# A change to a kernel

A Trainium2 kernel in Tile. Each change is traced through the code before it is run; then its result is given, and at the end why.

## The inputs

From the reference program:

~~~python
D_MODEL = 1024
BATCH = 1
SEQ = 256
DEPTH = 1
HEAD_DIM = 64
N_HEADS_A = 8
DILATED_PATTERNS = ((128, 1), (512, 4), (2048, 16))
N_HEADS_B = 4
DIFF_V_DIM = 2 * HEAD_DIM
WIDTH_A = N_HEADS_A * HEAD_DIM
WIDTH_B = N_HEADS_B * DIFF_V_DIM
N_ALIBI_HEADS = N_HEADS_A + N_HEADS_B
ALIBI_IDX_A = (0, 1, 3, 4, 6, 7, 9, 10)
ALIBI_IDX_B = (2, 5, 8, 11)
IN_SIZES = (WIDTH_A, WIDTH_A, WIDTH_A,
            N_HEADS_B * 2 * HEAD_DIM, N_HEADS_B * 2 * HEAD_DIM, WIDTH_B,
            D_MODEL, D_MODEL)
IN_TOTAL = sum(IN_SIZES)
Q_BLOCK = 128
MASK_VALUE = -1e30
N_EXPERTS = 32
TOP_K = 4
D_EXPERT = D_MODEL
SWIGLU_ALPHA = 1.702
SWIGLU_LIMIT = 7.0
MOE_BLOCK = 256
LN_EPS = 1e-5
SUBLN_EPS = 1e-5
DEEPNORM_ALPHA = (2.0 * DEPTH) ** 0.25
DEEPNORM_BETA = (8.0 * DEPTH) ** -0.25
kernel_name = "hybrid_dilated_diffattn_moe_encoder"
_drawn_inputs = setup_inputs
def setup_inputs(seed: int = 0) -> dict:
    key = jax.random.key(seed)
    ks = jax.random.split(key, 24)
    f32 = jnp.float32
    def nrm(k, shape, scale):
        return jax.random.normal(k, shape, f32) * scale
    col_scale = np.ones((IN_TOTAL,), np.float32)
    offs = np.concatenate([[0], np.cumsum(IN_SIZES)])
    col_scale[offs[2]:offs[3]] = DEEPNORM_BETA
    col_scale[offs[5]:offs[6]] = DEEPNORM_BETA
    return {
        "x": jax.random.normal(ks[0], (BATCH, SEQ, D_MODEL), f32),
        "w_in": nrm(ks[1], (DEPTH, D_MODEL, IN_TOTAL), D_MODEL ** -0.5) * jnp.asarray(col_scale),
        "b_in": nrm(ks[2], (DEPTH, IN_TOTAL), 0.01),
        "lambda_q1": nrm(ks[3], (DEPTH, HEAD_DIM), 0.1),
        "lambda_k1": nrm(ks[4], (DEPTH, HEAD_DIM), 0.1),
        "lambda_q2": nrm(ks[5], (DEPTH, HEAD_DIM), 0.1),
        "lambda_k2": nrm(ks[6], (DEPTH, HEAD_DIM), 0.1),
        "subln_g": 1.0 + nrm(ks[7], (DEPTH, DIFF_V_DIM), 0.02),
        "w_proj_a": nrm(ks[8], (DEPTH, WIDTH_A, D_MODEL), WIDTH_A ** -0.5),
        "w_proj_b": nrm(ks[9], (DEPTH, WIDTH_B, D_MODEL), WIDTH_B ** -0.5),
        "w_out": nrm(ks[10], (DEPTH, D_MODEL, D_MODEL), D_MODEL ** -0.5 * DEEPNORM_BETA),
        "b_out": nrm(ks[11], (DEPTH, D_MODEL), 0.01),
        "ln1_g": 1.0 + nrm(ks[12], (DEPTH, D_MODEL), 0.02),
        "ln1_b": nrm(ks[13], (DEPTH, D_MODEL), 0.02),
        "w_router": nrm(ks[14], (DEPTH, D_MODEL, N_EXPERTS), D_MODEL ** -0.5),
        "b_router": nrm(ks[15], (DEPTH, N_EXPERTS), 0.01),
        "w_up": nrm(ks[16], (DEPTH, N_EXPERTS, D_MODEL, 2 * D_EXPERT), D_MODEL ** -0.5),
        "b_up": nrm(ks[17], (DEPTH, N_EXPERTS, 2 * D_EXPERT), 0.01),
        "w_down": nrm(ks[18], (DEPTH, N_EXPERTS, D_EXPERT, D_MODEL), D_EXPERT ** -0.5 * DEEPNORM_BETA),
        "b_down": nrm(ks[19], (DEPTH, N_EXPERTS, D_MODEL), 0.01),
        "ln2_g": 1.0 + nrm(ks[20], (DEPTH, D_MODEL), 0.02),
        "ln2_b": nrm(ks[21], (DEPTH, D_MODEL), 0.02),
    }
def setup_inputs(seed=0):
    import zlib
    import numpy as np
    out = dict(_drawn_inputs(seed))
    spreads = {}
    factors = {'lambda_q1': 4.454,
     'lambda_k1': 3.542,
     'lambda_q2': 41.794,
     'subln_g': 6.367,
     'b_out': 4.079,
     'b_router': 4.124,
     'b_up': 8.0,
     'b_down': 8.0,
     'ln2_g': 8.695,
     'ln2_b': 8.113}
    for name, (base, spread) in spreads.items():
        noise = np.random.default_rng([zlib.crc32(name.encode()), seed]).standard_normal(out[name].shape)
        drawn = base * np.exp(spread * noise) if base else spread * noise
        out[name] = __import__('jax').numpy.asarray(drawn.astype(out[name].dtype))
    for name, factor in factors.items():
        out[name] = (out[name] * factor).astype(out[name].dtype)
    return out
~~~

## The kernel

This version passes the check below. Parts that the changes do not touch are left out, as marked.

~~~python
import math
from contextlib import ExitStack
import numpy as np
import concourse.bass as bass
import concourse.tile as tile
from concourse import mybir
from concourse._compat import with_exitstack
F32 = mybir.dt.float32
F32R = mybir.dt.float32r
BF16 = mybir.dt.bfloat16
I32 = mybir.dt.int32
AF = mybir.ActivationFunctionType
ALU = mybir.AluOpType
PSUM = bass.MemoryType.PSUM
DRAM = bass.MemoryType.DRAM
P = 128
D = 1024
T = 256
NT = T // P
KD = D // P
NE = 32
TOPK = 4
CAP = 64
HD = 64
FE = 1024
ALPHA = 2.0 ** 0.25
LAM0 = 0.8 - 0.6 * math.exp(0.0)
EPS = 1e-5
LIMIT = 7.0
SWA = 1.702
BIG = 3.0e38
SLOPES = (2.0 ** (-8.0 * np.arange(1, 13) / 12.0)).astype(np.float32)
IDX_A = (0, 1, 3, 4, 6, 7, 9, 10)
IDX_B = (2, 5, 8, 11)
C_ID, C_TRI, C_IO, C_DIST, C_NLC = 0, 128, 256, 384, 896
C_SEL = 1408
C_ALL = 1440
def constants():
    c = np.zeros((P, C_ALL), np.float32)
    p = np.arange(P)
    c[:, C_ID:C_ID + P] = np.eye(P)
    c[:, C_TRI:C_TRI + P] = (p[:, None] < p[None, :])
    c[:, C_IO:C_IO + P] = (p % CAP + 1)[None, :]
    c[:, C_SEL:] = (p[:, None] % NE == np.arange(NE)[None, :])
    t = np.arange(T)
    d = np.abs(t[:, None] - t[None, :])
    n = (d <= 64).astype(int) + (d % 4 == 0) + (d % 16 == 0)
    nlc = np.where(n > 0, -np.log(np.maximum(n, 1)), 1e30)
    for tt in range(NT):
        c[:, C_DIST + tt * T:C_DIST + (tt + 1) * T] = d[tt * P:(tt + 1) * P]
        c[:, C_NLC + tt * T:C_NLC + (tt + 1) * T] = nlc[tt * P:(tt + 1) * P]
    return c
def bcast(ap, n, inner):
    return bass.AP(tensor=ap.tensor, offset=ap.offset, ap=[[0, n], [1, inner]])
@with_exitstack
def encoder(ctx, tc, x, xt, w_mix, b_in, lam, b_out, ln1b, cols, b_r, w_ex, b_up, b_dn,
            cst, out):
    nc = tc.nc
    V, S, G, PE = nc.vector, nc.scalar, nc.gpsimd, nc.tensor
    big = ctx.enter_context(tc.tile_pool(name="big", bufs=1))
    const = ctx.enter_context(tc.tile_pool(name="const", bufs=1))
    small = ctx.enter_context(tc.tile_pool(name="small", bufs=2))
    moe = ctx.enter_context(tc.tile_pool(name="moe", bufs=1))
    SLOTS = ("a0", "qa", "qb", "tab", "v", "pt", "p", "gbc", "oa", "ob", "ga", "bup", "gb", "s0", "s1", "s2", "w0", "w1",
             "x0", "x1")
    def slot(n, dt=F32):
        return big.tile([P, 2048], dt, name=f"r_{n}", tag=f"r_{n}")
    def part(t, lo, n, a):
        return t[:, lo:lo + n].rearrange("p (a b) -> p a b", a=a)
    ident = const.tile([P, P], F32, name="ident")
    io1 = const.tile([P, P], F32, name="io1")
    ones = const.tile([P, P], F32, name="ones")
    V.memset(ones, 1.0)
    epsc = const.tile([P, 1], F32, name="epsc")
    V.memset(epsc, EPS)
    sel = const.tile([3 * NE, NE], BF16, name="sel")
    bupp = const.tile([3 * NE, 2 * FE], BF16, name="bupp")
    x1 = const.tile([P, NT, D], F32, name="x1")
    posm = const.tile([P, NT, NE], F32, name="posm")
    gat = const.tile([P, NT, NE], F32, name="gat")
    gatT = const.tile([NE + 1, NT, P], F32, name="gatT")
    cnti = const.tile([P, NE + 1], I32, name="cnti")
    here = {}
    stream = [("g", 0), ("u", 0)]
    for e in range(NE):
        stream += [(("g", e + 1), ("d", e), ("u", e + 1)), (("d", e),)][e == NE - 1]
    stream = [(b, e, m) for b, e in stream for m in range(4)]
    def load():
        n = len(here)
        b, e, m = stream[n]
        r = slot(SLOTS[n % len(SLOTS)])
        here[b, e, m] = part(r, 0, 2048, 2)
        c = 1024 if n == len(stream) - 1 else 2048
        for i in range(0, 2048, c):
            nc.sync.dma_start(r[:, i:i + c], w_ex[e, 4 * "gud".index(b) + m, :, i:i + c])
    def weights(b, e):
        while (b, e, 3) not in here:
            load()
        return lambda k: here[b, e, k // 2][:, k % 2]
    with ExitStack() as c1:
        c1.enter_context(tc.manual_schedule())
        psm = c1.enter_context(tc.tile_pool(name="psm", bufs=4, space=PSUM))
        pss = c1.enter_context(tc.tile_pool(name="pss", bufs=1, space=PSUM))
        pst = c1.enter_context(tc.tile_pool(name="pst", bufs=2, space=PSUM))
        xraw = x1.rearrange("p a (c t) -> p (a c) t", t=T)
        xtv = xt.rearrange("(k p) t -> p k t", p=P)
        sl = [slot(n) for n in ("s0", "s1", "s2")]
        slabs = {}
        def load_slab(n, c=2048):
            slabs[n] = sl[n % 3]
            for i in range(0, 2048, c):
                nc.sync.dma_start(slabs[n][:, i:i + c], w_mix[n, :, i:i + c])
# ... lines 113 to 117 left out
        bcol = const.tile([P, 73], F32, name="bcol")
        S.dma_start(bcol, cols[:, 0:73])
        load_slab(1)
        v = part(slot("v"), 0, 2048, NT)
        tb = slot("tab")
        dist, nlc, vbc = (part(tb, a, b, NT) for a, b in ((0, 512), (512, 512), (1024, 1024)))
        nc.sync.dma_start(vbc[:, 0], bcast(b_in[1024:1536], P, 512))
        load_slab(2)
        xs2 = [part(slot(n, F32R), 0, 2048, 4) for n in ("x0", "x1")]
        xhl = [xs2[k // 4][:, k % 4] for k in range(KD)]
        nbq = const.tile([P, 41], F32, name="nbq")
        V.tensor_scalar(nbq, bcol[:, :41], -0.125, None, op0=ALU.mult)
        g08 = const.tile([P, 1], F32, name="g08")
        V.tensor_scalar(g08, bcol[:, 40:41], 1.0 - LAM0, None, op0=ALU.mult)
        ws = [slot("w0", F32R), slot("w1", F32R)]
        pieces_in = {}
        def split(n):
# ... lines 135 to 148 left out
        def at(n, f, *a):
            hooks.setdefault(n, []).append((f, a))
        def next_piece(n):
            for f, a in hooks.pop(n - 1, ()):
                f(*a)
            if n + 3 < 28 * 4:
                split(n + 3)
            return pieces_in.pop(n)
# ... lines 157 to 169 left out
        def products_t(os, n, data, ks, last):
            for i, k in enumerate(ks):
                w = next_piece(n + i)
                for tt in range(NT):
                    h, l = data(k, tt)
                    PE.matmul(os[tt], h, w[:, :512], start=k == 0, stop=False)
                    PE.matmul(os[tt], h, w[:, 512:], start=False, stop=False)
                    PE.matmul(os[tt], l, w[:, :512], start=False, stop=k == last)
        def products_q(o, w, i, tt):
            for a in range(2):
                k = 2 * i + a
                (h, l), wh, wl = merged(k, tt), w[:, a * 256:(a + 1) * 256], w[:, 512 + a * 256:512 + (a + 1) * 256]
                PE.matmul(o, h, wh, start=k == 0, stop=False)
                PE.matmul(o, h, wl, start=False, stop=False)
                PE.matmul(o, l, wh, start=False, stop=k == KD - 1)
        def banks():
            return [psm.tile([P, 512], F32, name="pt", tag="mm") for _ in range(2)]
        qk = [part(slot(n), 0, 2048, 8) for n in ("qa", "qb")]
        gates = [part(slot(n), 0, 2048, NT) for n in ("ga", "gb")]
        gbc = slot("gbc")
        def x_of(k, tt):
            return xhl[k][:, tt * P:(tt + 1) * P], xhl[k][:, T + tt * P:T + (tt + 1) * P]
        def unit(n):
            b, c, u = n // 6, n // 2 % 3, n % 2
            pt = banks()
            if n >= 12 or c == 0:
                products_t(pt, 4 * n, x_of, range(KD), KD - 1)
            else:
                products_f(pt, 4 * n)
            for i in range(2):
                if n >= 12:
                    f = (n - 12) * 256
                    g = gates[f // 1024][:, i, f % 1024:f % 1024 + 512]
                    V.tensor_add(g, pt[i], gbc[:, f:f + 512])
                    if n >= 16:
                        S.activation(g, g, AF.Sigmoid)
                elif c == 0:
                    V.tensor_add(v[:, i, b * 512:b * 512 + 512], pt[i], vbc[:, b])
                else:
                    f = 12 * b + 4 * (c - 1) + 2 * u + i
                    o = qk[b][:, 4 * (c - 1) + 2 * u + i]
                    S.activation(o, pt[i][:, :T], AF.Identity, bias=(bcol if c == 2 else nbq)[:, f:f + 1], scale=1.0)
                    V.tensor_add(o, pt[i][:, T:], o)
        rp, rt = slot("p"), slot("pt")
        ps_ = [part(rp, i * 512, 512, NT) for i in range(4)]
        pTs = [part(rt, i * 512, 512, NT) for i in range(2)]
        tabs_ = [part(rt, 1024 + i * 512, 512, NT) for i in range(2)]
        count = {}
        def turn(name, ts):
            count[name] = count.get(name, -1) + 1
            return ts[count[name] % len(ts)]
        oT = [part(slot(n, F32R), 0, 2048, 8) for n in ("oa", "ob")]
        ob = moe.tile([P, 4, T], F32, name="ob", tag="y")
        def table(head, masked):
            t = turn("tab", tabs_)
            if masked:
                S.activation(t, dist, AF.Copy, scale=float(SLOPES[head]))
                G.tensor_add(t, t, nlc)
            else:
                S.activation(t, dist, AF.Copy, scale=float(SLOPES[head]))
            return t
        def softmaxes(b, c, tabs):
            sc = pss.tile([P, 2, NT, T], F32, name="sc")
# ... lines 233 to 236 left out
            nm = small.tile([P, 4], F32, name="nm")
            z = small.tile([P, 4], F32, name="z")
            ps = []
            for j in range(2):
                p = turn("p", ps_)
                for tt in range(NT):
                    i = 2 * j + tt
                    s = moe.tile([P, T], F32, name="s", tag=("gc", "sg", "at", "y2")[i])
# ... lines 245 to 248 left out
            rz = small.tile([P, 4], F32, name="rz")
            V.reciprocal(rz, z)
            held[b, c] = ps, rz
        held = {}
        def transposed(p, e):
            tp = pst.tile([P, NT, T], F32, name="pt", tag="tp")
            for st in range(NT):
                for tt in range(NT):
                    PE.transpose(tp[:, st, tt * P:(tt + 1) * P], p[:, tt, st * P:(st + 1) * P], ident)
            t = turn("pT", pTs)
            (S.copy if e is S else V.tensor_copy)(t, tp)
            return t
        def scaled_a(hp):
            ps, rz = held[0, hp]
            for j in range(2):
                V.tensor_scalar(ps[j][:, 0], ps[j][:, 0], rz[:, 2 * j:2 * j + 1], None, op0=ALU.mult)
                S.activation(ps[j][:, 1], ps[j][:, 1], AF.Copy, scale=rz[:, 2 * j + 1:2 * j + 2])
        def turned_a(hp):
            held[0, hp] = [transposed(p, e) for p, e in zip(held[0, hp][0], (S, V))]
        def values_a(hp):
            pts = held.pop((0, hp))
            pv = psm.tile([P, 512], F32, name="pv", tag="mm")[:, :T]
            for st in range(NT):
                for j in range(2):
                    c = (2 * hp + j) * HD
                    PE.matmul(pv[j * HD:(j + 1) * HD], v[:, st, c:c + HD], pts[j][:, st], start=st == 0,
                              stop=st == NT - 1)
            S.copy(oT[0][:, hp], pv)
            V.tensor_sub(oT[0][:, 4 + hp], pv, oT[0][:, hp].bitcast(F32))
        def scaled_b(h):
            (p1, p2), rz = held[1, h]
            nl2 = small.tile([P, 2], F32, name="nl2")
            V.tensor_scalar(nl2, rz[:, 2:4], nlam, None, op0=ALU.mult)
            for tt in range(NT):
                S.activation(p2[:, tt], p2[:, tt], AF.Copy, scale=nl2[:, tt:tt + 1])
                V.scalar_tensor_tensor(p1[:, tt], p1[:, tt], rz[:, tt:tt + 1], p2[:, tt], op0=ALU.mult, op1=ALU.add)
        def turned_b(h):
            held[1, h] = transposed(held[1, h][0][0], S)
        def values_b(h):
            dT = held.pop((1, h))
            pv = psm.tile([P, 512], F32, name="pv", tag="mm")[:, :T]
            c = 512 + h * P
            for st in range(NT):
                PE.matmul(pv, v[:, st, c:c + P], dT[:, st], start=st == 0, stop=st == NT - 1)
            S.copy(ob[:, h], pv)
        def squares_b():
            sq = part(rp, 0, 1024, 4)
            ms = pst.tile([P, 512], F32, name="pt", tag="tp")
            for h in range(4):
                S.activation(sq[:, h], ob[:, h], AF.Square)
                for tt in range(NT):
                    i = 2 * h + tt
                    PE.matmul(ms[:, i:i + 1], sq[:, h, tt * P:(tt + 1) * P], ones[:, 0:1], start=True, stop=True)
            S.activation(rq, ms[:, 0:8], AF.Sqrt, bias=epsc, scale=1.0 / P)
            V.reciprocal(rq, rq)
        def subln_b():
            rb = pss.tile([P, 8, P], F32, name="sc")
            for i in range(8):
                PE.matmul(rb[:, i], rq[:, i:i + 1].to_broadcast([P, P]), ident, start=True, stop=True)
            for h in range(4):
                V.scalar_tensor_tensor(ob[:, h], ob[:, h], g08, rb[:, 2 * h:2 * h + 2].rearrange("p a b -> p (a b)"),
                                       op0=ALU.mult, op1=ALU.mult)
            S.copy(oT[1][:, 0:4], ob)
            V.tensor_sub(oT[1][:, 4:8], ob, oT[1][:, 0:4].bitcast(F32))
        rq = small.tile([P, 8], F32, name="rq")
        lamt = moe.tile([P, 4, HD], F32, name="lamt", tag="oh", bufs=2)
        wr = moe.tile([P, KD, NE], F32, name="wr", tag="ot", bufs=2)
        trif = moe.tile([P, P], F32, name="trif", tag="ot", bufs=2)
        brr = small.tile([1, NE], F32, name="brr")
        def small_loads():
            nc.sync.dma_start(tb[:, 0:1024], cst[:, C_DIST:C_DIST + 1024])
            nc.sync.dma_start(ident, cst[:, C_ID:C_ID + P])
            nc.sync.dma_start(vbc[:, 1], bcast(b_in[2560:3072], P, 512))
            nc.sync.dma_start(lamt.rearrange("p a b -> p (a b)"), bcast(lam, P, 4 * HD))
        def more_loads():
            nc.sync.dma_start(wr.rearrange("p a b -> p (a b)"), cols[:, 73:73 + KD * NE])
            nc.sync.dma_start(brr, b_r[None, :])
            nc.sync.dma_start(trif, cst[:, C_TRI:C_TRI + P])
            nc.sync.dma_start(io1, cst[:, C_IO:C_IO + P])
            nc.sync.dma_start(sums, cst[:, C_SEL:])
            nc.sync.dma_start(bo, bcast(b_out, P, D))
        def x_loads():
            for tt in range(NT):
                nc.sync.dma_start(xs[:, tt], x[tt * P:(tt + 1) * P])
            nc.sync.dma_start(gbc, bcast(b_in[3072:5120], P, 2048))
        def lambdas():
            lp = moe.tile([P, 2, HD], F32, name="lp", tag="og")
            V.tensor_mul(lp, lamt[:, 0:2], lamt[:, 2:4])
            ls = small.tile([P, 2], F32, name="ls")
            V.tensor_reduce(ls, lp, axis=mybir.AxisListType.X, op=ALU.add)
            le = small.tile([P, 2], F32, name="le")
            S.activation(le, ls, AF.Exp)
            V.tensor_sub(nlam, le[:, 1:2], le[:, 0:1])
            V.tensor_scalar(nlam, nlam, -LAM0, None, op0=ALU.add)
        bup = slot("bup")[:3 * NE]
        def bias_loads():
            for i in range(3):
                nc.sync.dma_start(bup[i * NE:(i + 1) * NE], b_up)
        def bias_part(m):
            c = slice(m * 256, (m + 1) * 256)
            if m < 3:
                q = slice(m * NE, (m + 1) * NE)
                G.tensor_copy(sel[q], ident[q, q])
            G.tensor_copy(bupp[:, c], bup[:, c])
            G.tensor_sub(bup[:, c], bup[:, c], bupp[:, c])
            for i in range(1, 3):
                q = slice(i * NE, (i + 1) * NE)
                G.tensor_copy(bupp[q, c], bup[q, c])
            q = slice(2 * NE, 3 * NE)
            G.tensor_sub(bup[q, c], bup[q, c], bupp[q, c])
            G.tensor_copy(bupp[q, c], bup[q, c])
        xs = x1
        bo = moe.tile([P, D], F32, name="bo", tag="xe0")
        def residual_in(tt):
            V.scalar_tensor_tensor(xs[:, tt], xs[:, tt], ALPHA, bo, op0=ALU.mult, op1=ALU.add)
        def gate_sigmoids():
            S.activation(gates[0], gates[0], AF.Sigmoid)
        wrg = const.tile([P, KD, NE], F32, name="wrg")
        sums = const.tile([P, NE], F32, name="sums")
        lgb = const.tile([1, NE], F32, name="lgb")
        csm = const.tile([P, NE], F32, name="csm")
        lgbb = const.tile([P, NE], F32, name="lgbb")
        ones16 = const.tile([P, P], BF16, name="ones16")
        tri16 = const.tile([P, P], BF16, name="tri16")
        def router_parts():
            G.tensor_copy(ones16, ones)
            G.tensor_copy(tri16, trif)
            V.tensor_mul(wrg, wr, bcol[:, 41:49, None].to_broadcast([P, KD, NE]))
            pl = pst.tile([P, 512], F32, name="pt", tag="tp")
            PE.matmul(pl[:, 128:384], ones, wrg.rearrange("p a b -> p (a b)"), start=True, stop=True)
            V.tensor_reduce(csm, pl[:, 128:384].rearrange("p (a b) -> p b a", a=KD), axis=mybir.AxisListType.X, op=ALU.add)
            V.tensor_scalar(csm, csm, -1.0 / D, None, op0=ALU.mult)
            V.tensor_add(wrg, wrg, csm[:, None].to_broadcast([P, KD, NE]))
            for k in range(KD):
                PE.matmul(pl[:1, :NE], bcol[:, 49 + k:50 + k], wr[:, k], start=k == 0, stop=k == KD - 1)
            V.tensor_add(lgb, pl[:1, :NE], brr)
            PE.matmul(pl[:, 64:64 + NE], ones[0:1], lgb, start=True, stop=True)
            V.tensor_copy(lgbb, pl[:, 64:64 + NE])
        nlam = const.tile([P, 1], F32, name="nlam")
        def x_parts(k):
            q, xr = slice(k % 4, k % 4 + 2), xraw[:, k:k + 2]
            S.copy(xs2[k // 4][:, q, :T], xr)
            V.tensor_sub(xs2[k // 4][:, q, T:], xr, xs2[k // 4][:, q, :T].bitcast(F32))
        dummy = small.tile([P, 1], F32, name="dummy")
        tables = {}
        def tables_a(hp):
            tables[0, hp] = [table(IDX_A[2 * hp + j], True) for j in range(2)]
        def table_b(h):
            tables[1, h] = [table(IDX_B[h], False)] * 2
        def scores(b, c):
            softmaxes(b, c, tables.pop((b, c)))
        x_parts(0)
        split(0)
        split(1)
        x_parts(2)
        split(2)
        at(0, x_parts, 4)
        at(1, x_parts, 6)
        at(1, small_loads)
        at(5, more_loads)
        at(9, load)
        at(13, x_loads)
        at(20, lambdas)
        for i in range(4):
            for n, f in ((17, tables_a), (21, lambda i: scores(0, i)), (24, scaled_a), (26, turned_a), (28, values_a)):
                at(n + 5 * i, f, i)
            for n, f in ((43, table_b), (45, lambda i: scores(1, i)), (48, scaled_b), (50, turned_b), (52, values_b)):
                at(n + 5 * i, f, i)
        at(39, load)
        at(34, bias_loads)
        for i in range(8):
            at(46 + 7 * i, bias_part, i)
        for n in (63, 64, 69, 70, 75, 82, 93, 95, 97, 99, 101):
            at(n, load)
        at(69, squares_b)
        at(71, subln_b)
# ... lines 425 to 428 left out
        for n in range(20):
            if n < 12 and n % 6 > 1 or n % 2 == 0:
                unit(n)
        mh, ml = (part(slot(n, F32R), 0, 2048, KD) for n in ("x0", "x1"))
        def merged(k, tt):
            return mh[:, k, tt * P:(tt + 1) * P], ml[:, k, tt * P:(tt + 1) * P]
        def merge(h, br):
            pt = banks()
            products_t(pt, 80 + 8 * h + 4 * br, lambda k, tt: (oT[br][:, k, tt * P:(tt + 1) * P],
                                                              oT[br][:, 4 + k, tt * P:(tt + 1) * P]), range(4), 3)
            for tt in range(NT):
                c = slice(h * 512, (h + 1) * 512)
                g = gates[br][:, tt, c]
                V.tensor_mul(g, pt[tt], g)
                if br:
                    V.tensor_add(g, g, gates[0][:, tt, c])
        def merged_turned(h, tts):
            for tt in tts:
                tp = pst.tile([P, 4, P], F32, name="pt", tag="tp")
                for k in range(4):
                    PE.transpose(tp[:, k], gates[1][:, tt, (4 * h + k) * P:(4 * h + k + 1) * P], ident)
                o = slice(4 * h, 4 * h + 4), slice(tt * P, (tt + 1) * P)
                S.copy(mh[:, o[0], o[1]], tp)
                V.tensor_sub(ml[:, o[0], o[1]], tp, mh[:, o[0], o[1]].bitcast(F32))
        at(81, lambda: S.activation(dummy, gates[1][:, 1, 1023:1024], AF.Sqrt))
        at(90, merged_turned, 0, (0, 1))
        at(97, merged_turned, 1, (0,))
        at(98, merged_turned, 1, (1,))
        for h in range(2):
            for br in range(2):
                merge(h, br)
        st = const.tile([P, NT, 4, 6], F32, name="st")
        lgq = pss.tile([P, NT, 512], F32, name="lgq", tag="sc")
        lgp = lgq[:, :, P:P + NE]
        lq = const.tile([P, NT, P], F32, name="lq")
        def turned_x(u, tt, xT):
            tp = pst.tile([P, 2, P], F32, name="pt", tag="tp")
            for j in range(2):
                PE.transpose(tp[:, j], xs[:, tt, (2 * u + j) * P:(2 * u + j + 1) * P], ident)
            S.copy(xT[:, tt], tp)
        def logits(u, tt, xT):
            for j in range(2):
                k = 2 * u + j
                g = slice(k % 4 * NE, (k % 4 + 1) * NE)
                if u < 3:
                    PE.matmul(lgq[g, tt, :P], wrg[:, k], xT[:, tt, j], start=k < 4, stop=k >= 2)
                else:
                    PE.matmul(lgp[:, tt], xT[:, tt, j], wrg[:, k], start=False, stop=j == 1)
        def summed(u, tt, py):
            xq = xs[:, tt, u * 256:(u + 1) * 256]
            V.tensor_add(xq, py[tt], xq)
            V.bn_stats(st[:, tt, u], xq)
        mv = small.tile([P, NT, 2], F32, name="mv")
        rs = small.tile([P, NT], F32, name="rs")
        ri = small.tile([P, NT], F32, name="ri")
        nmr = small.tile([P, NT], F32, name="nmr")
        lg = const.tile([P, NT, NE], F32, name="lg")
        top = const.tile([P, NT, 8], F32, name="top")
        nv1 = small.tile([P, NT], F32, name="nv1")
        rep = const.tile([P, NT, NE], F32, name="rep")
        ex = const.tile([P, NT, NE], F32, name="ex")
        s16 = const.tile([P, NT, NE], BF16, name="s16")
        zs = small.tile([P, NT], F32, name="zs")
        V.memset(top, BIG)
        def stats(tt):
            V.bn_aggr(mv[:, tt], st[:, tt].rearrange("p a b -> p (a b)"))
            S.activation(rs[:, tt:tt + 1], mv[:, tt, 1:2], AF.Sqrt, bias=epsc, scale=1.0)
            V.reciprocal(ri[:, tt:tt + 1], rs[:, tt:tt + 1])
        def normed(tt):
            t = slice(tt, tt + 1)
            V.scalar_tensor_tensor(nmr[:, t], mv[:, tt, 0:1], -1.0, ri[:, t], op0=ALU.mult, op1=ALU.mult)
            for q in range(2):
                c = slice(q * 512, (q + 1) * 512)
                S.activation(x1[:, tt, c], xs[:, tt, c], AF.Identity, bias=nmr[:, t], scale=ri[:, t])
        def largest(tt):
            V.scalar_tensor_tensor(lg[:, tt], lgp[:, tt], ri[:, tt:tt + 1], lgbb, op0=ALU.mult, op1=ALU.add)
            t8 = small.tile([P, 8], F32, name="t8")
            V.max(t8, lg[:, tt])
            V.tensor_copy(top[:, tt, :TOPK], t8[:, :TOPK])
            V.match_replace(rep[:, tt], top[:, tt], lg[:, tt], -BIG)
            V.tensor_scalar(s16[:, tt], rep[:, tt], -1e38, None, op0=ALU.is_lt)
        xTs = [moe.tile([P, NT, 2, P], F32, name="xT", tag=t) for t in ("gc", "sg", "at", "y2")]
        def both(f, u):
            for tt in range(NT):
                f(u, tt, xTs[u])
        def logit_sums():
            for tt in range(NT):
                PE.matmul(lgp[:, tt], lq[:, tt], sums, start=True, stop=False)
# ... lines 517 to 520 left out
        py = banks()
# ... lines 522 to 525 left out
        py = banks()
# ... lines 527 to 530 left out
        for tt in range(NT):
            summed(2, tt, [p[:, :256] for p in py])
        py = [p[:, :256] for p in banks()]
        pieces = [next_piece(108 + i) for i in range(4)]
        def quarter(tt, i):
            products_q(py[tt], pieces[i], i, tt)
# ... lines 537 to 541 left out
        for tt in range(NT):
# ... lines 543 to 561 left out
        rk = pst.tile([P, 512], F32, name="pt", tag="tp")
        for tt in range(NT):
# ... lines 564 to 571 left out
    def onehot(pos):
        oh = moe.tile([P, NT, 2, CAP], F32, name="oh", tag="oh", bufs=2)
        sh = [P, NT, 2, CAP]
        V.tensor_tensor(oh, io1[:, :].rearrange("p (a b) -> p a b", a=2)[:, None].to_broadcast(sh),
                        pos[:, :, :, None].to_broadcast(sh), op=ALU.is_equal)
        return oh
    def gather_half(ps, oh, xe, h, tag="m"):
        px = ps.tile([P, 4, P], F32, name="px", tag=tag)
        for k in range(4):
            for tt in range(NT):
                PE.matmul(px[:, k], x1[:, tt, (4 * h + k) * P:(4 * h + k + 1) * P],
                          oh[:, tt].rearrange("p a b -> p (a b)"), start=tt == 0, stop=tt == NT - 1)
        for k in range(4):
            f = 41 + 4 * h + k
            S.activation(xe[:, 4 * h + k], px[:, k], AF.Identity, bias=bcol[:, f + 8:f + 9], scale=bcol[:, f:f + 1])
    def gates_of(ps, oh, i, g):
        sh = [P, NT, 2, CAP]
        og = moe.tile([P, NT, 2, CAP], F32, name="og", tag="og")
        V.tensor_mul(og, oh[:, :, i:i + 1].to_broadcast(sh), g[:, :, None, None].to_broadcast(sh))
        po = ps.tile([P, NT, P], F32, name="po", tag="m")
        for tt in range(NT):
            PE.transpose(po[:, tt], og[:, tt].rearrange("p a b -> p (a b)"), ident)
        ot = moe.tile([P, NT, P], F32, name="ot", tag="ot", bufs=2)
        V.tensor_copy(ot, po)
        return ot
    def up(ps, tag, xe, i, w, bias, o, hooks=()):
        pu = ps.tile([P, 512], F32, name="p" + tag)
        hooks = dict(hooks)
        for h in range(2):
            bias(pu[h * CAP:(h + 1) * CAP], o + h * 512)
        for k in range(KD):
            for h in range(2):
                PE.matmul(pu[h * CAP:(h + 1) * CAP], xe[:, k, i * CAP:(i + 1) * CAP],
                          w(k)[:, h * 512:(h + 1) * 512], start=False, stop=k == KD - 1)
            if k in hooks:
                hooks[k]()
        return pu
    def gate(pg):
        gc = moe.tile([P, 512], F32, name="gc", tag="gc")
        V.tensor_scalar(gc, pg, LIMIT, None, op0=ALU.min)
        sg = moe.tile([P, 512], F32, name="sg", tag="sg")
        S.activation(sg, gc, AF.Sigmoid, scale=SWA)
        V.tensor_mul(sg, sg, gc)
        return sg
    def glu(pu, sg):
        uc = moe.tile([P, 512], F32, name="uc", tag="gc")
        V.tensor_scalar(uc, pu, LIMIT, -LIMIT, op0=ALU.min, op1=ALU.max)
        V.scalar_tensor_tensor(uc, uc, 1.0, sg, op0=ALU.add, op1=ALU.mult)
        return uc
    def turned(ps, a):
        pa = ps.tile([P, 4, P], F32, name="pa", tag="m")
        for j in range(4):
            PE.transpose(pa[:, j], a[:, j * P:(j + 1) * P], ident)
        at = moe.tile([P, 4, P], F32, name="at", tag="at")
        S.copy(at, pa)
        return at
    def down(ps, at, w):
        pd = ps.tile([P, 512], F32, name="pd")
        for k in range(KD):
            for dh in range(2):
                PE.matmul(pd[dh * CAP:(dh + 1) * CAP], at[:, k % 4, k // 4 * CAP:(k // 4 + 1) * CAP],
                          w(k)[:, dh * 512:(dh + 1) * 512], start=k == 0, stop=k == KD - 1)
        y = moe.tile([P, 512], F32, name="y2", tag="y2")
        S.copy(y, pd)
        return y
    def routed(o, tt, dh, ot, y, start, stop):
        q = slice(dh * CAP, (dh + 1) * CAP)
        PE.matmul(o, ot[q, tt], y[q], start=start, stop=stop)
    with ExitStack() as c2:
        acc_ps = c2.enter_context(tc.tile_pool(name="acc_ps", bufs=1, space=PSUM, reuse_waits="tile"))
        ps = c2.enter_context(tc.tile_pool(name="ps", bufs=1, space=PSUM, reuse_waits="tile"))
        acc = [[acc_ps.tile([P, 512], F32, name=f"acc{tt}{dh}") for dh in range(2)] for tt in range(NT)]
        ordered = ExitStack()
        ordered.enter_context(tc.manual_schedule())
        def softmax4():
            for tt in range(NT):
                S.activation(ex[:, tt], lg[:, tt], AF.Exp, bias=nv1[:, tt:tt + 1], scale=1.0)
            V.tensor_mul(ex, ex, s16)
            V.tensor_reduce(zs, ex, axis=mybir.AxisListType.X, op=ALU.add)
            S.activation(dummy, zs[:, 0:1], AF.Sigmoid)
            V.reciprocal(zs, zs)
            V.tensor_mul(gat, ex, zs[:, :, None].to_broadcast([P, NT, NE]))
        def counts():
            ct = ps.tile([P, NE], F32, name="ct", tag="m")
            for tt in range(NT):
                PE.matmul(ct, ones16, s16[:, tt], start=tt == 0, stop=tt == NT - 1)
            cnt = const.tile([P, NE + 1], F32, name="cnt")
            V.tensor_copy(cnt[:, :NE], ct)
            V.tensor_reduce(cnt[:, NE:], cnt[:, :NE], axis=mybir.AxisListType.X, op=ALU.max)
            V.tensor_copy(cnti, cnt)
        bdn = moe.tile([NE + 1, D], F32, name="bdn", tag="y")
        V.memset(gatT[NE:NE + 1], ALPHA)
        def down_biases():
            gt = ps.tile([P, T], F32, name="gt", tag="m")
            for tt in range(NT):
                PE.transpose(gt[:NE, tt * P:(tt + 1) * P], gat[:, tt], ident)
            V.tensor_copy(gatT[:NE], gt[:NE].rearrange("e (a b) -> e a b", a=NT))
            for tt in range(NT):
                for dh in range(2):
                    PE.matmul(acc[tt][dh], gatT[:, tt], bdn[:, dh * 512:(dh + 1) * 512], start=False, stop=False)
        def spread(c, m):
            pr = ps.tile([P, 512], F32, name="pr", tag="m")
            for k in range(4):
                PE.matmul(pr[:, k * P:(k + 1) * P], bcol[:, c + k:c + k + 1].to_broadcast([P, P]), m, start=True, stop=True)
            return pr
        def residual(dh):
            ai = moe.tile([P, P], F32, name="ai", tag="og")
            V.tensor_scalar(ai, ident, ALPHA, None, op0=ALU.mult)
            pr = spread(41 + 4 * dh, ai)
            xg = moe.tile([P, NT, 512], F32, name="xg", tag="y")
            for tt in range(NT):
                V.tensor_mul(xg[:, tt], x1[:, tt, dh * 512:(dh + 1) * 512], pr)
                PE.matmul(acc[tt][dh], ident, xg[:, tt], start=False, stop=False)
        def bias_of(e):
            def bias(o, c):
                PE.matmul(o, sel[:, e:e + 1].to_broadcast([3 * NE, CAP]), bupp[:, c:c + 512], start=True, stop=False)
            return bias
        xes, ohs, ots, ys, acts = {}, {}, {}, {}, {}
        def prepare(q):
            ohs[q] = onehot(posm[:, :, 2 * q:2 * q + 2])
            xes[q] = moe.tile([P, KD, P], F32, name="xe", tag=f"xe{q % 2}")
        def gate_of(e, hooks=()):
            acts[e] = gate(up(ps, "g", xes[e // 2], e % 2, weights("g", e), bias_of(e), 0, hooks))
        def up_of(e, hooks=()):
            acts[e] = glu(up(ps, "u", xes[e // 2], e % 2, weights("u", e), bias_of(e), FE, hooks), acts[e])
        def turn_of(e):
            acts[e] = turned(ps, acts[e])
        def down_of(e):
            ys[e] = down(ps, acts.pop(e), weights("d", e))
        def gates_for(e):
            ots[e] = gates_of(ps, ohs[e // 2], e % 2, gat[:, :, e])
        def combine(e):
            ot, y = ots.pop(e), ys.pop(e)
            for tt in range(NT):
                for dh in range(2):
                    routed(acc[tt][dh], tt, dh, ot, y, e == 0, e == NE - 1)
        prepare(0)
        for h in range(2):
            gather_half(ps, ohs[0], xes[0], h, ("m", "pd")[h])
        softmax4()
        S.dma_start(bdn[:NE], b_dn)
        S.dma_start(bdn[NE:], ln1b[None, :])
        gate_of(0, {3: counts})
        up_of(0, {3: lambda: gates_for(0)})
        for e in range(NE):
            n = e + 1
            nq = n // 2 + 1
            more = n % 2 and nq < NE // 2
            def first(n=n, nq=nq):
                prepare(nq)
                gather_half(ps, ohs[nq], xes[nq], 0)
            if n < NE:
                hooks = {5: lambda e=e: turn_of(e)}
                if more:
                    hooks[1] = first
                if n == NE - 1:
                    rows2, fo = part(slot(SLOTS[4]), 0, 2048, 2), part(slot(SLOTS[5]), 0, 2048, 2)
                    def rows(j, dh):
                        S.copy(rows2[:, j, dh * 512:(dh + 1) * 512], spread(57 + 8 * j + 4 * dh, ident))
                    for k, a in zip((1, 2, 3, 4), ((0, 0), (0, 1), (1, 0), (1, 1))):
                        hooks[k] = lambda a=a: rows(*a)
                gate_of(n, hooks)
            else:
                S.activation(dummy, ots[e][:, 0, 0:1], AF.Sqrt, bias=epsc, scale=0.0)
                turn_of(e)
            down_of(e)
            if n < NE:
                hooks = {2: lambda e=e: combine(e), 6: lambda n=n: gates_for(n)}
                if more:
                    hooks[4] = lambda nq=nq: gather_half(ps, ohs[nq], xes[nq], 1)
                up_of(n, hooks)
            if e == 15:
                down_biases()
            if e in (17, 19):
                residual((e - 17) // 2)
            if e == 3:
                most = nc.values_load(cnti[0:1, NE:NE + 1], min_val=0, max_val=T)
        combine(NE - 1)
        def final(h):
            ms = small.tile([P, NT, 2], F32, name="ms2")
            rr = small.tile([P, NT], F32, name="rr2")
            rs = small.tile([P, NT], F32, name="rs2")
            nm = small.tile([P, 1], F32, name="nm2")
            sts = [small.tile([P, 2, 6], F32, name=f"st2{tt}") for tt in range(NT)]
            def stats(tt, i):
                V.bn_stats(sts[tt][:, i], h[tt][i])
            def root(tt):
                V.bn_aggr(ms[:, tt], sts[tt].rearrange("p a b -> p (a b)"))
                S.activation(rr[:, tt:tt + 1], ms[:, tt, 1:2], AF.Sqrt, bias=epsc, scale=1.0)
            def block(tt, i):
                c = slice(i * 512, (i + 1) * 512)
                o, r = fo[:, tt, c], rs[:, tt:tt + 1]
                if (tt, i) == (0, 1):
                    S.activation(o, h[tt][i], AF.Identity, bias=nm, scale=r)
                    G.tensor_mul(o, o, rows2[:, 0, c])
                    G.tensor_add(o, o, rows2[:, 1, c])
                else:
                    V.scalar_tensor_tensor(o, h[tt][i], ms[:, tt, 0:1], rows2[:, 0, c], op0=ALU.subtract, op1=ALU.mult)
                    V.scalar_tensor_tensor(o, o, r, rows2[:, 1, c], op0=ALU.mult, op1=ALU.add)
                ((S if (tt, i) == (0, 1) else nc.sync)).dma_start(out[tt * P:(tt + 1) * P, c], o)
            stats(0, 0)
# ... lines 773 to 780 left out
            for b in ((0, 0), (1, 0), (1, 1), (0, 1)):
                block(*b)
        final(acc)
        ordered.close()
        with tc.If(most > CAP), ExitStack() as c3:
            dr = c3.enter_context(tc.tile_pool(name="dr", bufs=1, space=DRAM))
            hs = part(slot(SLOTS[0]), 0, 2048, NT)
            for tt in range(NT):
                for i in range(2):
                    V.tensor_copy(hs[:, tt, i * 512:(i + 1) * 512], acc[tt][i])
            pg = part(slot(SLOTS[1]), 0, 2 * NE * NT, NE)
            for tt in range(NT):
                V.tensor_copy(pg[:, :, tt], posm[:, tt])
                V.tensor_copy(pg[:, :, NT + tt], gat[:, tt])
            pgd = dr.tile([P, NE, 2 * NT], F32, name="pgd")
            nc.sync.dma_start(pgd, pg)
            with tc.For_i(0, NE, 1) as e:
                n = nc.values_load(cnti[0:1, bass.ds(e, 1)], min_val=0, max_val=T)
                with tc.If(n > CAP):
                    ws = {}
                    names = iter(SLOTS[2:4] + SLOTS[6:])
                    for m in range(12):
                        r = slot(next(names))
                        ws["gud"[m // 4], m % 4] = part(r, 0, 2048, 2)
                        nc.sync.dma_start(r, w_ex[bass.ds(e, 1), m].rearrange("a p n -> p (a n)"))
                    r2 = slot(next(names))
                    rc = slot(next(names))
                    bt = r2[0:1]
                    nc.sync.dma_start(bt, b_up[bass.ds(e, 1)])
                    pc = rc[:, 0:2 * NT]
                    nc.sync.dma_start(pc, pgd[:, bass.ds(e, 1)].rearrange("p a c -> p (a c)"))
                    def bias(o, c):
                        PE.matmul(o, ones[0:1, :CAP], bt[:, c:c + 512], start=True, stop=False)
                    for m, b0 in enumerate((CAP, 3 * CAP)):
                        with tc.If(n > b0):
                            pos = small.tile([P, NT, 2], F32, name="pos")
                            for i in range(2):
                                V.tensor_scalar(pos[:, :, i], pc[:, :NT], float(-b0 - i * CAP), None, op0=ALU.add)
                            oh = onehot(pos)
                            xe = moe.tile([P, KD, P], F32, name="xe", tag="xe0")
                            for h in range(2):
                                gather_half(ps, oh, xe, h)
                            for i in range(2):
                                w = lambda b: lambda k: ws[b, k // 2][:, k % 2]
                                ot = gates_of(ps, oh, i, pc[:, NT:])
                                sg = gate(up(ps, "g", xe, i, w("g"), bias, 0))
                                a = glu(up(ps, "u", xe, i, w("u"), bias, FE), sg)
                                y = down(ps, turned(ps, a), w("d"))
                                for tt in range(NT):
                                    for dh in range(2):
                                        pc2 = ps.tile([P, 512], F32, name="pc2", tag="m")
                                        routed(pc2, tt, dh, ot, y, True, True)
                                        hv = hs[:, tt, dh * 512:(dh + 1) * 512]
                                        V.tensor_add(hv, hv, pc2)
            final([[hs[:, tt, i * 512:(i + 1) * 512] for i in range(2)] for tt in range(NT)])
_INS = ["x", "xt", "w_mix", "b_in", "lam", "b_out", "ln1_b", "cols",
        "b_router", "w_ex", "b_up", "b_down", "cst"]
def kernel(**inputs):
    import concourse.bacc as bacc
    from concourse.bass_utils import run_bass_kernel_spmd
    a = {k: np.asarray(v)[0] for k, v in inputs.items()}
    a["xt"] = np.ascontiguousarray(a["x"].T)
    a["lam"] = np.concatenate([a["lambda_q1"], a["lambda_q2"], a["lambda_k1"], a["lambda_k2"]])
    rows = np.concatenate([a[k] for k in ("b_in", "subln_g", "ln1_g", "ln1_b", "ln2_g", "ln2_b")]).reshape(-1, P)
    wr = a["w_router"].reshape(KD, P, NE).transpose(1, 0, 2).reshape(P, KD * NE)
    a["cols"] = np.concatenate([rows.T, wr], axis=1)
    a["cst"] = constants()
    def tiles(w, r0, rows, columns):
        w = w[r0:r0 + rows * P].reshape(rows, P, -1, columns).transpose(2, 1, 0, 3)
        return w.reshape(-1, P, 2048)
    def wide(w):
        h = [tiles(w, r, 4, 512) for r in range(0, len(w), 512)]
        return np.stack(h, axis=1).reshape(-1, P, 2048)
    wi = a["w_in"]
    a["w_mix"] = np.concatenate(
        [wide(wi[:, 1024:1536]), tiles(wi[:, :1024], 0, KD, 256), wide(wi[:, 2560:3072]), tiles(wi[:, 1536:2560], 0, KD, 256)]
        + [wide(wi[:, 3072:])]
        + [wide(a[w][:, h * 512:(h + 1) * 512]) for h in range(2) for w in ("w_proj_a", "w_proj_b")]
        + [wide(a["w_out"][:, :512]), tiles(a["w_out"][:, 512:], 0, KD, 256)])
    up = a["w_up"].reshape(NE, 4, 2, P, 2, FE).transpose(0, 4, 1, 3, 2, 5).reshape(NE, 8, P, 2048)
    dn = a["w_down"].reshape(NE, 4, 2, P, D).transpose(0, 1, 3, 2, 4).reshape(NE, 4, P, 2048)
    a["w_ex"] = np.concatenate([up, dn], axis=1)
    nc = bacc.Bacc("TRN2", target_bir_lowering=False, num_devices=1)
    arrays, args = {}, []
    for name in _INS:
        v = np.ascontiguousarray(a[name])
        arrays["in_" + name] = v
        args.append(nc.dram_tensor("in_" + name, v.shape, mybir.dt.from_np(v.dtype), kind="ExternalInput").ap())
    o = nc.dram_tensor("out_0", (T, D), F32, kind="ExternalOutput").ap()
    with tile.TileContext(nc) as tc:
        encoder(tc, *args, o)
    r = run_bass_kernel_spmd(nc, [arrays], core_ids=[0])
    return r.results[0]["out_0"].reshape(1, T, D)
~~~

## The check

Each version is built for the chip and then run in the instruction-level simulator with its race detector on. The run must end, and the outputs must be finite and agree with the reference within bounds. A version can fail by a data race, a semaphore race, a deadlock, NaN or inf, wrong values, a read of memory that it has not written, or a refusal by the build. The simulator fills memory that was never written with NaN and refuses most reads of bytes that still belong to an earlier tile. Tile gives a tile its slot at its first write; tiles of one tag take their slots in the order in which the code first writes them, while other ready work may be reordered; a deadlock over slots is found when the kernel is built.

## Change 1, to the kernel above

~~~diff
--- before.py
+++ after.py
@@ -61,7 +61,7 @@
     const = ctx.enter_context(tc.tile_pool(name="const", bufs=1))
     small = ctx.enter_context(tc.tile_pool(name="small", bufs=2))
     moe = ctx.enter_context(tc.tile_pool(name="moe", bufs=1))
-    SLOTS = ("a0", "qa", "qb", "tab", "v", "pt", "p", "gbc", "oa", "ob", "ga", "bup", "gb", "s0", "s1", "s2", "w0", "w1",
+    SLOTS = ("a0", "a1", "a2", "qa", "qb", "tab", "v", "pt", "p", "gbc", "oa", "ob", "ga", "bup", "gb", "s0", "s1", "s2", "w0", "w1",
              "x0", "x1")
     def slot(n, dt=F32):
         return big.tile([P, 2048], dt, name=f"r_{n}", tag=f"r_{n}")
@@ -85,6 +85,7 @@
     for e in range(NE):
         stream += [(("g", e + 1), ("d", e), ("u", e + 1)), (("d", e),)][e == NE - 1]
     stream = [(b, e, m) for b, e in stream for m in range(4)]
+    LAST = [SLOTS[(stream.index(("u", NE - 2, 0)) + i) % len(SLOTS)] for i in range(2)]
     def load():
         n = len(here)
         b, e, m = stream[n]
@@ -219,7 +220,7 @@
             count[name] = count.get(name, -1) + 1
             return ts[count[name] % len(ts)]
         oT = [part(slot(n, F32R), 0, 2048, 8) for n in ("oa", "ob")]
-        ob = moe.tile([P, 4, T], F32, name="ob", tag="y")
+        ob = moe.tile([P, 4, T], F32, name="ob", tag="xe1")
         def table(head, masked):
             t = turn("tab", tabs_)
             if masked:
@@ -363,7 +364,7 @@
             V.scalar_tensor_tensor(xs[:, tt], xs[:, tt], ALPHA, bo, op0=ALU.mult, op1=ALU.add)
         def gate_sigmoids():
             S.activation(gates[0], gates[0], AF.Sigmoid)
-        wrg = const.tile([P, KD, NE], F32, name="wrg")
+        wrg = moe.tile([P, KD, NE], F32, name="wrg", tag="oh", bufs=2)
         sums = const.tile([P, NE], F32, name="sums")
         lgb = const.tile([1, NE], F32, name="lgb")
         csm = const.tile([P, NE], F32, name="csm")
@@ -406,7 +407,8 @@
         at(1, x_parts, 6)
         at(1, small_loads)
         at(5, more_loads)
-        at(9, load)
+        for n in (9, 10, 12):
+            at(n, load)
         at(13, x_loads)
         at(20, lambdas)
         for i in range(4):
@@ -460,7 +462,7 @@
         st = const.tile([P, NT, 4, 6], F32, name="st")
         lgq = pss.tile([P, NT, 512], F32, name="lgq", tag="sc")
         lgp = lgq[:, :, P:P + NE]
-        lq = const.tile([P, NT, P], F32, name="lq")
+        lq = moe.tile([P, NT, P], F32, name="lq", tag="og")
         def turned_x(u, tt, xT):
             tp = pst.tile([P, 2, P], F32, name="pt", tag="tp")
             for j in range(2):
@@ -659,16 +661,20 @@
             V.tensor_copy(cnt[:, :NE], ct)
             V.tensor_reduce(cnt[:, NE:], cnt[:, :NE], axis=mybir.AxisListType.X, op=ALU.max)
             V.tensor_copy(cnti, cnt)
-        bdn = moe.tile([NE + 1, D], F32, name="bdn", tag="y")
         V.memset(gatT[NE:NE + 1], ALPHA)
-        def down_biases():
+        def bias_rows(dh):
+            bdn = moe.tile([NE + 1, 512], F32, name="bdn", tag="y")
+            S.dma_start(bdn[:NE], b_dn[:, dh * 512:(dh + 1) * 512])
+            S.dma_start(bdn[NE:], ln1b[None, dh * 512:(dh + 1) * 512])
+            return bdn
+        def turned_gates():
             gt = ps.tile([P, T], F32, name="gt", tag="m")
             for tt in range(NT):
                 PE.transpose(gt[:NE, tt * P:(tt + 1) * P], gat[:, tt], ident)
             V.tensor_copy(gatT[:NE], gt[:NE].rearrange("e (a b) -> e a b", a=NT))
-            for tt in range(NT):
-                for dh in range(2):
-                    PE.matmul(acc[tt][dh], gatT[:, tt], bdn[:, dh * 512:(dh + 1) * 512], start=False, stop=False)
+        def down_biases(dh, bdn):
+            for tt in range(NT):
+                PE.matmul(acc[tt][dh], gatT[:, tt], bdn, start=False, stop=False)
         def spread(c, m):
             pr = ps.tile([P, 512], F32, name="pr", tag="m")
             for k in range(4):
@@ -678,10 +684,10 @@
             ai = moe.tile([P, P], F32, name="ai", tag="og")
             V.tensor_scalar(ai, ident, ALPHA, None, op0=ALU.mult)
             pr = spread(41 + 4 * dh, ai)
-            xg = moe.tile([P, NT, 512], F32, name="xg", tag="y")
-            for tt in range(NT):
-                V.tensor_mul(xg[:, tt], x1[:, tt, dh * 512:(dh + 1) * 512], pr)
-                PE.matmul(acc[tt][dh], ident, xg[:, tt], start=False, stop=False)
+            for tt in range(NT):
+                xg = moe.tile([P, 512], F32, name="xg", tag="y")
+                V.tensor_mul(xg, x1[:, tt, dh * 512:(dh + 1) * 512], pr)
+                PE.matmul(acc[tt][dh], ident, xg, start=False, stop=False)
         def bias_of(e):
             def bias(o, c):
                 PE.matmul(o, sel[:, e:e + 1].to_broadcast([3 * NE, CAP]), bupp[:, c:c + 512], start=True, stop=False)
@@ -709,8 +715,6 @@
         for h in range(2):
             gather_half(ps, ohs[0], xes[0], h, ("m", "pd")[h])
         softmax4()
-        S.dma_start(bdn[:NE], b_dn)
-        S.dma_start(bdn[NE:], ln1b[None, :])
         gate_of(0, {3: counts})
         up_of(0, {3: lambda: gates_for(0)})
         for e in range(NE):
@@ -725,7 +729,7 @@
                 if more:
                     hooks[1] = first
                 if n == NE - 1:
-                    rows2, fo = part(slot(SLOTS[4]), 0, 2048, 2), part(slot(SLOTS[5]), 0, 2048, 2)
+                    rows2, fo = (part(slot(n), 0, 2048, 2) for n in LAST)
                     def rows(j, dh):
                         S.copy(rows2[:, j, dh * 512:(dh + 1) * 512], spread(57 + 8 * j + 4 * dh, ident))
                     for k, a in zip((1, 2, 3, 4), ((0, 0), (0, 1), (1, 0), (1, 1))):
@@ -740,8 +744,12 @@
                 if more:
                     hooks[4] = lambda nq=nq: gather_half(ps, ohs[nq], xes[nq], 1)
                 up_of(n, hooks)
-            if e == 15:
-                down_biases()
+            if e in (9, 11):
+                bdn = bias_rows((e - 9) // 2)
+            if e == 9:
+                turned_gates()
+            if e in (10, 12):
+                down_biases((e - 10) // 2, bdn)
             if e in (17, 19):
                 residual((e - 17) // 2)
             if e == 3:
@@ -798,7 +806,7 @@
                 n = nc.values_load(cnti[0:1, bass.ds(e, 1)], min_val=0, max_val=T)
                 with tc.If(n > CAP):
                     ws = {}
-                    names = iter(SLOTS[2:4] + SLOTS[6:])
+                    names = iter([n for n in SLOTS[2:] if n not in LAST])
                     for m in range(12):
                         r = slot(next(names))
                         ws["gud"[m // 4], m % 4] = part(r, 0, 2048, 2)
@@ -860,7 +868,7 @@
     up = a["w_up"].reshape(NE, 4, 2, P, 2, FE).transpose(0, 4, 1, 3, 2, 5).reshape(NE, 8, P, 2048)
     dn = a["w_down"].reshape(NE, 4, 2, P, D).transpose(0, 1, 3, 2, 4).reshape(NE, 4, P, 2048)
     a["w_ex"] = np.concatenate([up, dn], axis=1)
-    nc = bacc.Bacc("TRN2", target_bir_lowering=False, num_devices=1)
+    nc = bacc.Bacc("TRN2", target_bir_lowering=False, num_devices=1, dynamic_dma_scratch_size=4096)
     arrays, args = {}, []
     for name in _INS:
         v = np.ascontiguousarray(a[name])
~~~

### Trace

1. The hunks, in order.
- `SLOTS` gains "a1" and "a2", going from 20 to 22 tags of 8192 bytes per partition.
- `LAST` is new: two slot names computed from the stream.
- `ob` moves from tag "y" to "xe1".
- `wrg` moves from const to moe tag "oh", bufs=2.
- Loads now run at hooks 9, 10 and 12 instead of only 9.
- `lq` moves from const to tag "og".
- `bdn` becomes two [33, 512] halves in tag "y"; `down_biases` splits into `bias_rows`, `turned_gates` and `down_biases`.
- `xg` becomes [P, 512] per `tt`.
- The early `bdn` DMAs go.
- `rows2, fo` use `LAST`.
- The calls move from e = 15 to e = 9 to 12.
- `names` skips `LAST`.
- The Bacc call takes `dynamic_dma_scratch_size=4096`.

2. Does it still fit? Growth is two slots: 2 × 2048 × 4 = 16384 bytes. Tag "y" held `ob` (4·256·4 = 4096), `bdn` (4096) and `xg` (4096); its printed tiles are now 512·4 = 2048, so 2048 come back. `wrg` is 8·32·4 = 1024 and fits the "oh" tile of 2·2·64·4 = 1024. `lq` is 2·128·4 = 1024 and fits "og" at 1024. `ob` at 4096 fits "xe1" (8·128·4 = 4096). The freed tile bytes are 4096. The Trainium skill's SBUF page puts the DMA-descriptor carveout at 16 KiB per partition; at 4096, 12288 come back. 12288 + 4096 = 16384, so the net is zero, given that the new argument is that carveout in bytes.

3. Does any DMA need the smaller scratch? The DMA page says those rings belong to SWDGE, issued from GpSimd, and that HWDGE has no SBUF ring. Every printed `dma_start` is on `nc.sync` or `S`, the dynamic ones in the `For_i` included. `G` only copies, adds, multiplies and subtracts. The shrink starves nothing printed.

4. Early loads. Before, hook 9 filled a0 and hook 39 filled qa. Now 9, 10 and 12 fill a0, a1 and a2, and 39 is load index 3, `SLOTS[3]` = qa. qa is last read by `scores(0, 3)` at hook 36. The eleven loads at 63 to 101 take indices 4 to 14: qb at 63 (last `scores(1, 3)` at 60), tab at 64 (`table_b` 58), v at 69 (`values_b` 67), pt at 70, p at 75 after `squares_b` at 69. These are the old pairings, and a1 and a2 have no earlier holder among the printed lines.

5. Rotation with 22, which is not a multiple of 4. Load n takes the slot of n−22, at least five blocks of four back. Loads for a block are issued by `weights` just before its products. Stream order g0, u0, g1, d0, u1, g2… equals the call order gate_of(n), down_of(e), up_of(n). Reads of n−22 are therefore already in the program before the new load, and the slot wait points backwards. Block straddling does no harm because `here` is keyed by m.

6. `LAST`. u30 is block 2 + 3·29 + 2 = 91, index 364. 364 mod 22 = 12, so `LAST` = ("ga", "bup"). The stream has 96 blocks, indices 0 to 383; the next tenant of slot 12 would be 386 and of slot 13 would be 387, which do not exist. Is u30 still being read? `rows2, fo` are made at e = 30, before `gate_of(31)`; `up_of(30)` ran at e = 29. The rows copies wait on those PE reads, which do not depend on them. The generator's own `n` leaves the loop's `n` untouched.

7. The overflow branch. `hs` takes a0 (last load 374) and `pg` a1 (375), both d30, consumed by `down_of(30)`. `names` has 20 − 2 = 18 entries and 12 + 2 = 14 are drawn: a2 through ob, then gb, s0, s1, s2. ga and bup are skipped, so `rows2` and `fo` survive for the second `final`. The comprehension's `n` does not replace the loaded count in `n > b0`.

8. Shared tags. "oh" has two slots: `lamt` (read by `lambdas` at 20), then `wrg`, then onehot 0 and onehot 1. `wrg` is read last in `logits`, u = 3, in the first phase; `prepare(1)` comes inside `gate_of(1)`. Could a third tenant evict `wrg` early? None is printed between. "og": `lp` dies in `lambdas`; `lq` is read by `logit_sums`; the next printed tenant is `gates_for(0)`. "xe1": `ob` is read last in `subln_b` at 71; the next is `prepare(1)`. `bo` is in xe0, a different tag. Lines 425-428 and 517-571 are left out, so the exact call positions there are not claimed.

9. `bdn` halves. At e = 9, `bias_rows(0)` writes rows 0-31 from `b_dn[:, 0:512]` and row 32 from `ln1b[None, 0:512]`: all 33 rows by 512 columns, so nothing unwritten is read. `turned_gates` fills `gatT[:NE]`; row 32 is the ALPHA memset. e = 10 gives `down_biases(0, bdn)`; e = 11 loads columns 512 to 1024; e = 12 gives `down_biases(1, bdn)`. Each dh is added once into both `acc[tt][dh]`. `gat` was finished by `softmax4` before `gate_of(0)`.

10. Could the single "y" slot lock up? The e = 11 DMA on ACT waits for the PE products of e = 10, which wait on work written earlier, the ACT DMAs and the VectorE copy among it. `xg` at e = 17 waits for e = 12. Within `residual`, the second `tensor_mul` waits for the PE read of the first `xg`; that matmul needs only the first multiply. `pr` stays in its "m" bank for both multiplies and no new "m" tile comes between them in the code. No cycle.

11. Accumulation. The PSUM page says `first_mm` clears the bank's bits. `combine(0)` with start true runs in `up_of(1)` at e = 0, before all the added start=False products; the stop comes at `combine(31)`. Row tiles: at dh = 1 `combine` uses partitions 64-127 and `down_biases` 0-32 on one bank, which that page warns of. `combine(10)` sits at hook 2 of `up_of(11)`, with all of k = 3 to 7 between, and a whole gate pass comes before the next `combine`.

12. Operands: `bdn` is fp32 in SBUF, [33, 512], one bank out. `V.tensor_mul(xg, x1, pr)` has one PSUM input. Both are legal.

13. Weighing. No fault is found in the printed lines. The riskiest access is the reuse of ga and bup for `rows2` and `fo`, closed by `LAST` starting at index 364, past which that slot has no load. What remains is the exact space balance and the hidden users of tags "oh", "og" and "xe1". The forecast is a pass.

Verdict before the run: it passes the check (chance of passing: 84 in 100).

### Result

The version passed the check. It also gave the right result on a Trainium2 chip.

## Why change 1 passed

A near version deadlocked:

~~~text
DeadlockException: Deadlock detected!
Tile r_qb_5827 (needed by I-5828, InstDMACopy from kernel.py::95) is waiting for a slot of tag 'r_qb' (without tag= or offset=, a tile's tag is its name) of pool 'big' (bufs=1); all of that tag's slots are held by r_qb_5731.
If the tiles on a line above must be live at the same time, raise bufs= for their tag or give some of them another tag.
  line 877, in kernel: with tile.TileContext(nc) as tc:
~~~

From that version to this one:

~~~diff
--- before.py
+++ after.py
@@ -86,4 +86,5 @@
         stream += [(("g", e + 1), ("d", e), ("u", e + 1)), (("d", e),)][e == NE - 1]
     stream = [(b, e, m) for b, e in stream for m in range(4)]
+    LAST = [SLOTS[(stream.index(("u", NE - 2, 0)) + i) % len(SLOTS)] for i in range(2)]
     def load():
         n = len(here)
@@ -729,5 +730,5 @@
                     hooks[1] = first
                 if n == NE - 1:
-                    rows2, fo = part(slot(SLOTS[4]), 0, 2048, 2), part(slot(SLOTS[5]), 0, 2048, 2)
+                    rows2, fo = (part(slot(n), 0, 2048, 2) for n in LAST)
                     def rows(j, dh):
                         S.copy(rows2[:, j, dh * 512:(dh + 1) * 512], spread(57 + 8 * j + 4 * dh, ident))
@@ -806,5 +807,5 @@
                 with tc.If(n > CAP):
                     ws = {}
-                    names = iter(SLOTS[2:4] + SLOTS[6:])
+                    names = iter([n for n in SLOTS[2:] if n not in LAST])
                     for m in range(12):
                         r = slot(next(names))
~~~

The risk is where `rows2` and `fo` live. `rows2` is first written by the hooks of `gate_of(31)` and read in `final`, after `combine(NE - 1)`, so no weight load may want its slot in between; `fo` is first written in `final` and takes its slot only there. A tag with bufs=1 gives its slot back only after the earlier tile's last use, which for `rows2` is a read; the message shows which tile holds the slot, and the code shows where it is read.

The stream has 384 loads. With 20 slots, `SLOTS[4]` and `SLOTS[5]` were last loaded at 364 and 365, and the next turns, 384 and 385, do not exist. That protected the passing kernel.

With 22 slots these names are qb and tab, whose next turns are 378 and 379, pieces 2 and 3 of u31. The near version kept the fixed numbers. The message says an `InstDMACopy` needs `r_qb_5827` while `r_qb_5731` holds tag `r_qb`: the load of piece 378 and `rows2`, the only `r_qb` tile that the code makes between loads 356 and 378. The load waits for `final`, which waits for expert 31, which needs that load.

`LAST = [SLOTS[(stream.index(("u", NE - 2, 0)) + i) % len(SLOTS)] for i in range(2)]` finds 364 and 365 again: 364 mod 22 = 12, so ga and bup, with next turns 386 and 387, past the end. Their u30 pieces are read by `up_of(30)` at e = 29, earlier in the program.

The trace in hindsight. The forecast was right. Step 6 decided it: block 91, index 364, ga and bup, no load at 386 or 387. It asked the very question that the near version answers with a deadlock, though it did not try the fixed numbers `SLOTS[4]` and `SLOTS[5]`. Step 11 measured the row-tile distance at the wrong place: the dh = 1 products run at e = 12, after `combine(12)` in `up_of(13)`; and distance by itself orders nothing. The sums recount: 16384 bytes added against 4096 + 12288, and 18 names with 14 drawn. Step 2 assumed what `dynamic_dma_scratch_size` means; the result settles that the kernel builds and fits, not that meaning. Step 8 rested in part on left-out lines, and the result settles its doubt over "oh", "og" and "xe1" only as far as this version ran.

To carry over. When a rotating list of slots changes length, recompute modulo the new length every fixed index that picks a slot for a long-lived tile, and check that no later load of the stream falls on that slot before the tile's last read.
